# A change to a kernel

A Trainium2 kernel in Tile. Each change is traced through the code before it is run; then its result is given, and at the end why.

## The reference

~~~python
import numpy as np
def setup_inputs():
    batch, seq_len, num_heads, head_dim = (8, 2048, 16, 64)
    return {'x': np.random.randn(batch, seq_len, num_heads, head_dim).astype(np.float32), 'cos': np.random.randn(seq_len, head_dim // 2).astype(np.float32), 'sin': np.random.randn(seq_len, head_dim // 2).astype(np.float32)}
def reference(x: np.ndarray, cos: np.ndarray, sin: np.ndarray) -> np.ndarray:
    head_dim = x.shape[-1]
    x1 = x[..., :head_dim // 2].copy()
    x2 = x[..., head_dim // 2:].copy()
    cos = cos[None, :, None, :].copy()
    sin = sin[None, :, None, :].copy()
    out1 = x1 * cos - x2 * sin
    out2 = x1 * sin + x2 * cos
    return np.concatenate([out1, out2], axis=-1).astype(np.float32)
import numpy as _np_drawn
_drawn = setup_inputs
def setup_inputs():
    _np_drawn.random.seed(165775339)
    return _drawn()
~~~

## The kernel

This version passes the check below.

~~~python
from contextlib import ExitStack
import concourse.bass as bass
import concourse.tile as tile
from concourse import bass_utils, mybir
from concourse._compat import with_exitstack
@with_exitstack
def kernel_body(
    ctx: ExitStack,
    tc: tile.TileContext,
    x: bass.AP,
    cos: bass.AP,
    sin: bass.AP,
    out: bass.AP,
):
    nc = tc.nc
    f16 = mybir.dt.float16
    f32 = mybir.dt.float32
    B, S, H, D = x.shape
    Dh = D // 2
    P = nc.NUM_PARTITIONS
    J = S // P
    NBUF = 5
    const_pool = ctx.enter_context(tc.tile_pool(name="rope_const", bufs=1))
    io_pool = ctx.enter_context(tc.tile_pool(name="rope_io", bufs=1))
    tmp_pool = ctx.enter_context(tc.tile_pool(name="rope_tmp", bufs=1))
    JA = 2
    head = const_pool.tile([P, JA, H, D], f32)
    x0 = x[0].rearrange("(p j) h d -> p j (h d)", j=J)
    sin_f = const_pool.tile([P, J, Dh], f32)
    cos_f = const_pool.tile([P, J, Dh], f32)
    cos_h = const_pool.tile([P, J, Dh], f16)
    sin_h = const_pool.tile([P, J, D], f16)
    nc.sync.dma_start(out=sin_f, in_=sin.rearrange("(p j) d -> p j d", j=J))
    nc.sync.dma_start(
        out=head.rearrange("p j h d -> p (j h d)"),
        in_=x0[:, 0:JA, :].rearrange("p j f -> p (j f)"),
    )
    nc.sync.dma_start(out=cos_f, in_=cos.rearrange("(p j) d -> p j d", j=J))
    buf = io_pool.tile([P, NBUF, J, H, D], f16)
    ring = []
    def in_ring(dma):
        if ring:
            tc.add_manual_dep(
                dma.ins,
                ring[-1].ins.name,
                mybir.DependencyInfo(mybir.DependencyClass.NoSync, mybir.DependencyReason.DATA),
                reason="order of the ring",
            )
        ring.append(dma)
        return dma
    def load(b, n=1):
        k = b % NBUF
        if n == 1:
            j0 = JA if b == 0 else 0
            dst = buf[:, k, j0:J, :, :].rearrange("p j h d -> p (j h d)")
            src = x[b].rearrange("(p j) h d -> p j (h d)", j=J)[:, j0:J, :].rearrange("p j f -> p (j f)")
        else:
            dst = buf[:, k : k + n, :, :, :].rearrange("p b j h d -> p b (j h d)")
            src = x[b : b + n].rearrange("b (p j) h d -> p b (j h d)", j=J)
        in_ring(nc.gpsimd.dma_start(out=dst, in_=src))
    def store(b, n=1, j0=0, j1=J):
        k = b % NBUF
        if n == 1:
            src = buf[:, k, j0:j1, :, :].rearrange("p j h d -> p (j h d)")
            dst = out[b].rearrange("(p j) h d -> p j (h d)", j=J)[:, j0:j1, :].rearrange("p j f -> p (j f)")
        else:
            src = buf[:, k : k + n, :, :, :].rearrange("p b j h d -> p b (j h d)")
            dst = out[b : b + n].rearrange("b (p j) h d -> p b (j h d)", j=J)
        return in_ring(nc.gpsimd.dma_start(out=dst, in_=src))
    def rotate(b, j0=0, j1=J):
        v = tmp_pool.tile([P, J, H, D], f16)
        n = j1 - j0
        js = slice(j0, j1)
        xt = buf[:, b % NBUF, js, :, :]
        shape = [P, n, H, 2, Dh]
        sin_b = sin_h[:, js, :].rearrange("p j (e d) -> p j e d", e=2).unsqueeze(2).to_broadcast(shape)
        cos_b = cos_h[:, js, :].unsqueeze(2).to_broadcast([P, n, 2 * H, Dh])
        xe = xt.rearrange("p j h (e d) -> p j h e d", e=2)
        nc.vector.tensor_mul(
            out=v[:, js, :, :].rearrange("p j h (e d) -> p j h e d", e=2),
            in0=xe[:, :, :, ::-1, :],
            in1=sin_b,
        )
        xw = xt.rearrange("p j h (e d) -> p j (h e) d", d=Dh)
        nc.vector.tensor_mul(out=xw, in0=xw, in1=cos_b)
        xa = xt.rearrange("p j h d -> p (j h d)")
        nc.vector.tensor_add(out=xa, in0=xa, in1=v[:, js, :, :].rearrange("p j h d -> p (j h d)"))
    load(0)
    load(1)
    nc.scalar.copy(out=sin_h[:, :, Dh:D], in_=sin_f)
    nc.scalar.mul(out=sin_h[:, :, 0:Dh], in_=sin_f, mul=-1.0)
    nc.scalar.copy(
        out=buf[:, 0, 0:JA, :, :].rearrange("p j h d -> p (j h d)"),
        in_=head.rearrange("p j h d -> p (j h d)"),
    )
    nc.scalar.copy(out=cos_h, in_=cos_f)
    rotate(0, 0, JA)
    store(0, 1, 0, 1)
    load(2, 2)
    load(4)
    rotate(0, JA, J)
    store(0, 1, 1, J)
    rotate(1)
    early = store(1)
    rotate(2)
    store(2)
    load(5, 2)
    load(7)
    rotate(3)
    rotate(4)
    store(3, 2)
    rotate(5)
    rotate(6)
    store(5, 2)
    rotate(7)
    gate = store(7, 1, 0, 9)
    store(7, 1, 9, J - JA)
    probe = const_pool.tile([16, 128], f32)
    for n in range(1, 17):
        d = nc.sync.dma_start(out=probe[0:n, :], in_=sin.rearrange("(p j) d -> p (j d)", j=J)[0:n, 0:128])
        if n == 1:
            tc.add_manual_dep(
                d.ins,
                early.ins.name,
                mybir.DependencyInfo(mybir.DependencyClass.Sync, mybir.DependencyReason.DATA),
                reason="behind this part",
            )
    last = buf[:, 7 % NBUF, J - JA : J, :, :].rearrange("p j h d -> p (j h d)")
    dst = out[B - 1].rearrange("(p j) h d -> p j (h d)", j=J)[:, J - JA : J, :].rearrange("p j f -> p (j f)")
    nc.scalar.copy(out=head.rearrange("p j h d -> p (j h d)"), in_=last)
    end = nc.sync.dma_start(out=dst, in_=head.rearrange("p j h d -> p (j h d)"))
    tc.add_manual_dep(
        end.ins,
        gate.ins.name,
        mybir.DependencyInfo(mybir.DependencyClass.Sync, mybir.DependencyReason.DATA),
        reason="the last rows go out behind this part",
    )
_INS = ['x', 'cos', 'sin']
_OUTS = [((8, 2048, 16, 64), 'float32')]
def kernel(**inputs):
    import numpy as _np
    import concourse.bacc as _bacc
    import concourse.tile as _tile
    from concourse import mybir as _mybir
    from concourse.bass_utils import run_bass_kernel_spmd as _run
    nc = _bacc.Bacc("TRN2", target_bir_lowering=False, num_devices=1)
    arrays, args = {}, []
    for name in _INS:
        a = _np.ascontiguousarray(inputs[name])
        if a.dtype.kind in "iu":
            a = a.astype(_np.int64)
        arrays[f"in_{name}_dram"] = a
        args.append(nc.dram_tensor(f"in_{name}_dram", a.shape, _mybir.dt.from_np(a.dtype), kind="ExternalInput").ap())
    for i, (shape, dtype) in enumerate(_OUTS):
        dt = _mybir.dt.from_np(_np.dtype(dtype))
        args.append(nc.dram_tensor(f"out_{i}_dram", shape, dt, kind="ExternalOutput").ap())
    with _tile.TileContext(nc) as tc:
        kernel_body(tc, *args)
    r = _run(nc, [arrays], core_ids=[0])
    got = tuple(r.results[0][f"out_{i}_dram"] for i in range(len(_OUTS)))
    return got[0]
~~~

## The check

Each version is built for the chip and then run in the instruction-level simulator with its race detector on. The run must end, and the outputs must be finite and agree with the reference within bounds. A version can fail by a data race, a semaphore race, a deadlock, NaN or inf, wrong values, a read of memory that it has not written, or a refusal by the build. The simulator fills memory that was never written with NaN and refuses most reads of bytes that still belong to an earlier tile. Tile gives a tile its slot at its first write; tiles of one tag take their slots in the order in which the code first writes them, while other ready work may be reordered; a deadlock over slots is found when the kernel is built.

## Change 1, to the kernel above

~~~diff
--- before.py
+++ after.py
@@ -50,7 +50,7 @@
         return dma
     def load(b, n=1):
         k = b % NBUF
-        if n == 1:
+        if n == 99:
             j0 = JA if b == 0 else 0
             dst = buf[:, k, j0:J, :, :].rearrange("p j h d -> p (j h d)")
             src = x[b].rearrange("(p j) h d -> p j (h d)", j=J)[:, j0:J, :].rearrange("p j f -> p (j f)")
@@ -60,7 +60,7 @@
         in_ring(nc.gpsimd.dma_start(out=dst, in_=src))
     def store(b, n=1, j0=0, j1=J):
         k = b % NBUF
-        if n == 1:
+        if n == 99:
             src = buf[:, k, j0:j1, :, :].rearrange("p j h d -> p (j h d)")
             dst = out[b].rearrange("(p j) h d -> p j (h d)", j=J)[:, j0:j1, :].rearrange("p j f -> p (j f)")
         else:
@@ -116,9 +116,9 @@
     gate = store(7, 1, 0, 9)
     store(7, 1, 9, J - JA)
     probe = const_pool.tile([16, 128], f32)
-    for n in range(1, 17):
+    for n in range(2, 17):
         d = nc.sync.dma_start(out=probe[0:n, :], in_=sin.rearrange("(p j) d -> p (j d)", j=J)[0:n, 0:128])
-        if n == 1:
+        if n == 99:
             tc.add_manual_dep(
                 d.ins,
                 early.ins.name,
~~~

### Trace

1. The hunks, in the diff's order.
   - `load`: the `n == 1` branch becomes `n == 99`, so every load takes the `else` form. Touches `load(0)`, `load(1)`, `load(4)`, `load(7)` and `buf` slots 0, 1, 4, 2.
   - `store`: same edit, so `j0` and `j1` are ignored. Touches the stores of batches 0, 1, 2, 7 and rows of `out`.
   - Probe loop: `range(2, 17)`, and the manual edge to `early` is never added. Touches `probe` and the SP queue.

2. Shapes of the new form: B=8, S=2048, P=128, J=16, NBUF=5. With n=1, `dst = buf[:, k : k + n, :, :, :]` is [128,1,16384] and `src = x[b : b + n]` rearranges to the same. For b=7, k=2 and `x[7:8]` stays in bounds. The fp32-to-fp16 cast stays on `nc.gpsimd`, where the Trainium skill's DMA page allows casts. Each partition's run is 64 KiB of fp32, as in `load(2, 2)`. The form is legal.

3. `load(0)` now also writes rows 0 and 1 of slot 0. Could it overwrite the later `nc.scalar.copy(out=buf[:, 0, 0:JA, ...])`? Both write one tile, `load(0)` comes first in code, and Tile's write-after-write tracking makes the copy wait for the load. Both carry the same x values rounded to fp16. `rotate(0, 0, JA)` follows the copy. Cost: the copy waits longer, and nothing more.

4. `store(0, 1, 0, 1)` now sends all 16 rows of slot 0, of which rows 2..15 are not yet rotated. Are those bytes written? `load(0)` wrote them, and Tile orders the read after it. Out[0] temporarily holds raw x there. Then `rotate(0, JA, J)` runs `tensor_mul(out=xw, in0=xw, ...)` in place on rows that this store reads; the write-after-read wait holds it until the store's DMA has completed. `store(0, 1, 1, J)` reads the result of that rotate. So the second store begins after the first has landed, through the chain store, multiply, add, store. Rows 0..15 of out[0] end correct.

5. Batches 1 to 6. `store(1)` and `store(2)` had full default ranges, so their bytes do not change. `load(5, 2)` takes slots 0 and 1 behind the reads of those stores. `load(7)` takes slot 2 behind `store(2)`. The ring edges keep code order and no edge points backwards, so no cycle appears.

6. Batch 7: `gate = store(7, 1, 0, 9)` and `store(7, 1, 9, J - JA)` each write all of out[7] from slot 2, after `rotate(7)`. Nothing modifies slot 2 between them, so the chain of step 4 is absent. The ring edge is `NoSync`. The DMA page says that nothing but the completion semaphore orders two DMAs' writes. Then `end` writes rows 14 and 15 on SP with an explicit Sync edge only to `gate`, not to the second store. Three writes overlap in DRAM where formerly they were disjoint.

7. What can order them? For the second store, against `gate` and `end`, only Tile's write-after-write tracking on `out`. Tile states that it generates all semaphores from the RAW/WAR/WAW history of instructions; the printed lines do not settle whether that history covers kernel argument tensors in DRAM. If it does, the second store waits on `gate`, and `end` waits on the second store. If it does not, this is a data race on out[7]. The suspicion stays open.

8. Would values differ in either case? Both stores send the same fp16 values cast to fp32. `end` sends `head`, an fp32 copy of the same fp16 `last` rows. All writers agree bit for bit, so wrong values are ruled out by `nc.scalar.copy(out=head..., in_=last)`.

9. `head` is rewritten at the end; its earlier readers are the copy into slot 0 and, in the final phase, `end`, all on a tracked tile. The initial load into it completed before the first copy.

10. Probe loop: n runs 2..16, 15 DMAs into `probe[0:n, :]`. They overlap in one tracked tile, so they are serialised. `probe` is never read. Dropping the edge to `early` only lets the series start sooner; `sin` is read-only input. `early` remains assigned and unused, which is harmless.

11. Weighing: addresses, bytes, casts and slot reuse all close. The riskiest new access is the second whole-batch store of batch 7 against `gate` and `end`. Only Tile's dependency tracking over `out` closes it; without that, a race on DRAM is the first failure. No printed line shows that tracking failing, and the data agree. The forecast is a pass, with a data race as the clear alternative.

Verdict before the run: it passes the check (chance of passing: 60 in 100).

### Result

The version passed the check.

## Why change 1 passed

A near version read memory that it had not written, or went out of bounds:

~~~text
RuntimeError: Attempt to read data for sbuf tensor buf_72 (id: 11) accessed memory that's uninitialized
~~~

From that version to this one:

~~~diff
--- before.py
+++ after.py
@@ -51,5 +51,5 @@
     def load(b, n=1):
         k = b % NBUF
-        if n == 2:
+        if n == 99:
             j0 = JA if b == 0 else 0
             dst = buf[:, k, j0:J, :, :].rearrange("p j h d -> p (j h d)")
@@ -61,5 +61,5 @@
     def store(b, n=1, j0=0, j1=J):
         k = b % NBUF
-        if n == 2:
+        if n == 99:
             src = buf[:, k, j0:j1, :, :].rearrange("p j h d -> p (j h d)")
             dst = out[b].rearrange("(p j) h d -> p j (h d)", j=J)[:, j0:j1, :].rearrange("p j f -> p (j f)")
@@ -119,5 +119,5 @@
     for n in range(2, 17):
         d = nc.sync.dma_start(out=probe[0:n, :], in_=sin.rearrange("(p j) d -> p (j d)", j=J)[0:n, 0:128])
-        if n == 2:
+        if n == 99:
             tc.add_manual_dep(
                 d.ins,
~~~

The load path could most easily have broken: every `load` now takes the `else` form, which must fill each slot that a `rotate` later reads. `dst = buf[:, k : k + n, :, :, :]` and `x[b : b + n]` scale with n, so n=1 fills one whole slot and `load(2, 2)` fills slots 2 and 3.

In the near version `if n == 2` sends `load(2, 2)` into the single-batch form, `buf[:, k, j0:J, :, :]`. That fills slot 2 only. No other line writes slot 3 before `rotate(3)` reads it. The message reports an uninitialized read of an SBUF tensor `buf_72`, likely `buf`; the reader is likely the first `tensor_mul` of `rotate(3)`. With `n == 99` that branch is dead. The deciding rule comes from the code and the message: an SBUF slot must be written before it is read.

The stores lose `j0` and `j1`, but their repeats are harmless in value. Out[0] is finished by the second store, which reads what the in-place multiply and add wrote after the first store. The writers of out[7] carry equal values, and the race detector reported nothing.

On a chip. No chip run of this version is shown, and a pass in the simulator leaves that open.

The trace in hindsight. The pass was forecast. Steps 2 and 4 decided it: legal whole-slot loads, and out[0] repaired by the second store.

Step 5 is false at "behind the reads of those stores", meaning `store(1)` and `store(2)`: `load(5, 2)` fills slots 0 and 1, read by the two stores of batch 0 and by `store(1)`; `store(2)` reads slot 2.

Step 9 is false at "its earlier readers are the copy into slot 0 and, in the final phase, `end`": only the copy precedes the rewrite, and `end` reads after it.

Step 7 left the ordering of overlapping writes to out[7] to a guess about Tile's tracking. The run reported no race there, without naming the mechanism. The passing kernel has disjoint ranges, rows 0..8, 9..13 and 14..15, so that doubt is new.

To carry over. When an edit reroutes a helper between a single-batch and a multi-batch branch, check for every call that the branch taken writes each slot a later reader uses, and that a widened store is ordered against the writes it overlaps and is either followed by a correct one or carries equal values.
